# Separating the write-out and read-back of the DRAM-staged transposes: later fetches in `turn`, `attend` and `cut_p`

A Trainium2 kernel in Tile, reviewed for correctness before it was run.

## The reference

~~~python
import jax, jax.numpy as jnp
from jax import lax
import numpy as np
D_MODEL = 2048
BATCH = 1
SEQ = 256
DEPTH = 1
POOL_WIDTH = D_MODEL // 2
POOL_WINDOWS = (2, 4, 8, 16)
N_POOL_GROUPS = len(POOL_WINDOWS)
POOL_GROUP = POOL_WIDTH // N_POOL_GROUPS
N_Q_HEADS = 16
N_KV_HEADS = 4
GROUP = N_Q_HEADS // N_KV_HEADS
HEAD_DIM = D_MODEL // N_Q_HEADS
NSA_WIDTH = N_Q_HEADS * HEAD_DIM
KV_WIDTH = N_KV_HEADS * HEAD_DIM
CMP_BLOCK = 32
CMP_STRIDE = 16
CMP_HIDDEN = 2 * HEAD_DIM
SEL_BLOCK = 64
N_SEL = 16
WINDOW = 512
Q_BLOCK = 128
ROPE_THETA = 10000.0
EPS = 1e-6
NEG = -1e30
FORCE = 1e6
N_BRANCHES = 2
IN_SPLITS = (POOL_WIDTH, POOL_WIDTH, NSA_WIDTH, KV_WIDTH, KV_WIDTH, KV_WIDTH, KV_WIDTH,
             KV_WIDTH, KV_WIDTH, NSA_WIDTH, 3 * N_Q_HEADS)
D_IN = sum(IN_SPLITS)
kernel_name = "hybrid_pool_nsa_gated_block"
def rmsnorm(x, w):
    xf = x.astype(jnp.float32)
    y = xf * lax.rsqrt(jnp.mean(xf * xf, axis=-1, keepdims=True) + EPS)
    return (y * w.astype(jnp.float32)).astype(x.dtype)
def rope(x, pos):
    half = HEAD_DIM // 2
    inv = ROPE_THETA ** (-jnp.arange(half, dtype=jnp.float32) / half)
    ang = pos.astype(jnp.float32)[:, None] * inv[None, :]
    cos = jnp.cos(ang)[None, :, None, :]
    sin = jnp.sin(ang)[None, :, None, :]
    xf = x.astype(jnp.float32)
    x1, x2 = xf[..., :half], xf[..., half:]
    return jnp.concatenate([x1 * cos - x2 * sin, x2 * cos + x1 * sin], axis=-1).astype(x.dtype)
def pool_mixer(u, mix, scale):
    b, s, _ = u.shape
    ug = u.reshape(b, s, N_POOL_GROUPS, POOL_GROUP)
    uf = ug.astype(jnp.float32)
    c = jnp.pad(jnp.cumsum(uf, axis=1), ((0, 0), (1, 0), (0, 0), (0, 0)))
    t = np.arange(s)
    win = np.array(POOL_WINDOWS)
    lo = np.maximum(t[:, None] + 1 - win[None, :], 0)
    cnt = jnp.asarray(np.minimum(t[:, None] + 1, win[None, :]).astype(np.float32))
    c_lo = c[:, lo, np.arange(N_POOL_GROUPS)[None, :]]
    mean = (c[:, 1:] - c_lo) / cnt[None, :, :, None]
    pooled = (mean - uf).astype(u.dtype)
    z = jnp.einsum("bsgc,gcd->bsgd", pooled, mix).reshape(b, s, POOL_WIDTH)
    return z * scale
def compress(kraw, pe, w1, w2):
    s = kraw.shape[1]
    n_cmp = (s - CMP_BLOCK) // CMP_STRIDE + 1
    idx = np.arange(n_cmp)[:, None] * CMP_STRIDE + np.arange(CMP_BLOCK)[None, :]
    kb = kraw[:, idx] + pe[None, None, :, None, :]
    hdn = jax.nn.silu(jnp.einsum("bnlhd,ldf->bnhf", kb, w1))
    return jnp.einsum("bnhf,fe->bnhe", hdn, w2)
def nsa_attention(q, kc, vc, ks, vs, kw, vw, gates):
    b, s = q.shape[0], q.shape[1]
    n_cmp = kc.shape[1]
    n_blk = s // SEL_BLOCK
    n_sel = min(N_SEL, n_blk)
    scale = HEAD_DIM ** -0.5
    cmp_end = jnp.arange(n_cmp) * CMP_STRIDE + CMP_BLOCK - 1
    ratio = SEL_BLOCK // CMP_STRIDE
    sub = CMP_BLOCK // CMP_STRIDE
    sel_idx = (np.arange(n_blk)[:, None, None] * ratio + np.arange(ratio)[None, :, None]
               - np.arange(sub)[None, None, :]).reshape(n_blk, ratio * sub)
    sel_valid = jnp.asarray((sel_idx >= 0) & (sel_idx < n_cmp))
    sel_idx = np.clip(sel_idx, 0, n_cmp - 1)
    ks_blk = ks.reshape(b, n_blk, SEL_BLOCK, N_KV_HEADS, HEAD_DIM).transpose(0, 3, 1, 2, 4)
    vs_blk = vs.reshape(b, n_blk, SEL_BLOCK, N_KV_HEADS, HEAD_DIM).transpose(0, 3, 1, 2, 4)
    kw_pad = jnp.pad(kw, ((0, 0), (WINDOW, 0), (0, 0), (0, 0)))
    vw_pad = jnp.pad(vw, ((0, 0), (WINDOW, 0), (0, 0), (0, 0)))
    gather = jax.vmap(jax.vmap(lambda kt, ix: kt[ix]))
    jblk = jnp.arange(n_blk)
    def block(i):
        s0 = i * Q_BLOCK
        qb = lax.dynamic_slice_in_dim(q, s0, Q_BLOCK, axis=1)
        gb = lax.dynamic_slice_in_dim(gates, s0, Q_BLOCK, axis=1)
        tpos = s0 + jnp.arange(Q_BLOCK)
        sc = jnp.einsum("bqhgd,bnhd->bhgqn", qb, kc, preferred_element_type=jnp.float32) * scale
        cvalid = cmp_end[None, :] <= tpos[:, None]
        p_c = jnp.where(cvalid, jax.nn.softmax(jnp.where(cvalid, sc, NEG), axis=-1), 0.0)
        o_c = jnp.einsum("bhgqn,bnhe->bqhge", p_c.astype(vc.dtype), vc)
        imp_c = p_c.sum(axis=2)
        imp = jnp.where(sel_valid, imp_c[..., sel_idx], 0.0).sum(-1)
        jt = (tpos // SEL_BLOCK)[:, None]
        forced = (jblk[None, :] == 0) | (jblk[None, :] == jt) | (jblk[None, :] == jt - 1)
        imp = jnp.where(forced, FORCE, imp)
        imp = jnp.where(jblk[None, :] > jt, NEG, imp)
        _, top = lax.top_k(imp, n_sel)
        kg = gather(ks_blk, top)
        vg = gather(vs_blk, top)
        kpos = top[..., None] * SEL_BLOCK + jnp.arange(SEL_BLOCK)
        svalid = kpos <= tpos[None, None, :, None, None]
        ss = jnp.einsum("bqhgd,bhqnld->bhgqnl", qb, kg, preferred_element_type=jnp.float32) * scale
        ss = jnp.where(svalid[:, :, None], ss, NEG)
        p_s = jax.nn.softmax(ss.reshape(ss.shape[:4] + (-1,)), axis=-1).reshape(ss.shape)
        o_s = jnp.einsum("bhgqnl,bhqnle->bqhge", p_s.astype(vg.dtype), vg)
        kwb = lax.dynamic_slice_in_dim(kw_pad, s0, WINDOW + Q_BLOCK, axis=1)
        vwb = lax.dynamic_slice_in_dim(vw_pad, s0, WINDOW + Q_BLOCK, axis=1)
        wpos = s0 - WINDOW + jnp.arange(WINDOW + Q_BLOCK)
        diff = tpos[:, None] - wpos[None, :]
        wvalid = (diff >= 0) & (diff < WINDOW) & (wpos[None, :] >= 0)
        sw = jnp.einsum("bqhgd,bkhd->bhgqk", qb, kwb, preferred_element_type=jnp.float32) * scale
        p_w = jax.nn.softmax(jnp.where(wvalid, sw, NEG), axis=-1)
        o_w = jnp.einsum("bhgqk,bkhe->bqhge", p_w.astype(vwb.dtype), vwb)
        return gb[..., 0:1] * o_c + gb[..., 1:2] * o_s + gb[..., 2:3] * o_w
    out = lax.map(block, jnp.arange(s // Q_BLOCK))
    return out.transpose(1, 0, 2, 3, 4, 5).reshape(b, s, NSA_WIDTH)
def setup_inputs(seed: int = 0) -> dict:
    key = jax.random.key(seed)
    ks = jax.random.split(key, 20)
    f32 = jnp.float32
    nrm = lambda k, shape, fan: jax.random.normal(k, shape, f32) * (fan ** -0.5)
    L = DEPTH
    return {
        "x": jax.random.normal(ks[0], (BATCH, SEQ, D_MODEL), f32),
        "norm_w": 1.0 + 0.05 * jax.random.normal(ks[1], (L, D_MODEL), f32),
        "w_in": nrm(ks[2], (L, D_MODEL, D_IN), D_MODEL),
        "pool_mix": nrm(ks[3], (L, N_POOL_GROUPS, POOL_GROUP, POOL_GROUP), POOL_GROUP),
        "pool_scale": 1.0 + 0.1 * jax.random.normal(ks[4], (L, POOL_WIDTH), f32),
        "cmp_pe_k": 0.1 * jax.random.normal(ks[5], (L, CMP_BLOCK, HEAD_DIM), f32),
        "cmp_w1_k": nrm(ks[6], (L, CMP_BLOCK, HEAD_DIM, CMP_HIDDEN), CMP_BLOCK * HEAD_DIM),
        "cmp_w2_k": nrm(ks[7], (L, CMP_HIDDEN, HEAD_DIM), CMP_HIDDEN),
        "cmp_pe_v": 0.1 * jax.random.normal(ks[8], (L, CMP_BLOCK, HEAD_DIM), f32),
        "cmp_w1_v": nrm(ks[9], (L, CMP_BLOCK, HEAD_DIM, CMP_HIDDEN), CMP_BLOCK * HEAD_DIM),
        "cmp_w2_v": nrm(ks[10], (L, CMP_HIDDEN, HEAD_DIM), CMP_HIDDEN),
        "w_pool_out": nrm(ks[11], (L, POOL_WIDTH, D_MODEL), POOL_WIDTH),
        "w_nsa_out": nrm(ks[12], (L, NSA_WIDTH, D_MODEL), NSA_WIDTH),
        "w_merge": nrm(ks[13], (L, D_MODEL, N_BRANCHES * D_MODEL), D_MODEL),
        "b_merge": 0.01 * jax.random.normal(ks[14], (L, N_BRANCHES * D_MODEL), f32),
        "w_out": nrm(ks[15], (L, D_MODEL, D_MODEL), D_MODEL),
        "final_norm_w": 1.0 + 0.05 * jax.random.normal(ks[16], (D_MODEL,), f32),
    }
def reference(x, norm_w, w_in, pool_mix, pool_scale, cmp_pe_k, cmp_w1_k, cmp_w2_k,
              cmp_pe_v, cmp_w1_v, cmp_w2_v, w_pool_out, w_nsa_out, w_merge, b_merge,
              w_out, final_norm_w):
    b, s, _ = x.shape
    pos = jnp.arange(s)
    n_cmp = (s - CMP_BLOCK) // CMP_STRIDE + 1
    cmp_pos = jnp.arange(n_cmp) * CMP_STRIDE + CMP_BLOCK - 1
    split_at = np.cumsum(IN_SPLITS)[:-1].tolist()
    for layer in range(DEPTH):
        h = rmsnorm(x, norm_w[layer])
        proj = h @ w_in[layer]
        (u_pool, g_pool, q, kc_raw, vc_raw, k_sel, v_sel, k_win, v_win,
         g_nsa, g_br) = jnp.split(proj, split_at, axis=-1)
        y_pool = pool_mixer(u_pool, pool_mix[layer], pool_scale[layer]) * jax.nn.silu(g_pool)
        y_a = y_pool @ w_pool_out[layer]
        heads = lambda t, n: t.reshape(b, s, n, HEAD_DIM)
        qh = rope(heads(q, N_Q_HEADS), pos).reshape(b, s, N_KV_HEADS, GROUP, HEAD_DIM)
        kc = rope(compress(heads(kc_raw, N_KV_HEADS), cmp_pe_k[layer], cmp_w1_k[layer],
                           cmp_w2_k[layer]), cmp_pos)
        vc = compress(heads(vc_raw, N_KV_HEADS), cmp_pe_v[layer], cmp_w1_v[layer], cmp_w2_v[layer])
        ksh = rope(heads(k_sel, N_KV_HEADS), pos)
        kwh = rope(heads(k_win, N_KV_HEADS), pos)
        gates = jax.nn.sigmoid(g_br).reshape(b, s, N_KV_HEADS, GROUP, 3)
        o_nsa = nsa_attention(qh, kc, vc, ksh, heads(v_sel, N_KV_HEADS), kwh,
                              heads(v_win, N_KV_HEADS), gates)
        y_b = (o_nsa * jax.nn.silu(g_nsa)) @ w_nsa_out[layer]
        gm = jax.nn.sigmoid(h @ w_merge[layer] + b_merge[layer]).reshape(b, s, N_BRANCHES, D_MODEL)
        merged = gm[:, :, 0] * y_a + gm[:, :, 1] * y_b
        x = x + merged @ w_out[layer]
    return rmsnorm(x, final_norm_w)
_drawn_inputs = setup_inputs
def setup_inputs(seed=0):
    import zlib
    import numpy as np
    out = dict(_drawn_inputs(seed))
    spreads = {}
    factors = {'cmp_pe_k': 8.0,
     'cmp_w1_k': 3.357,
     'cmp_w2_k': 3.213,
     'cmp_pe_v': 7.552,
     'b_merge': 47.565}
    for name, (base, spread) in spreads.items():
        noise = np.random.default_rng([zlib.crc32(name.encode()), seed]).standard_normal(out[name].shape)
        drawn = base * np.exp(spread * noise) if base else spread * noise
        out[name] = __import__('jax').numpy.asarray(drawn.astype(out[name].dtype))
    for name, factor in factors.items():
        out[name] = (out[name] * factor).astype(out[name].dtype)
    return out
~~~

## The kernel before

This version passed the check below.

Parts that the change does not touch are left out, as marked.

~~~python
import math
from collections import deque
import numpy as np
import concourse.bass as bass
import concourse.bacc as bacc
import concourse.tile as tile
from concourse import mybir
from concourse.bass_utils import run_bass_kernel_spmd
F32 = mybir.dt.float32
F32R = mybir.dt.float32r
BF16 = mybir.dt.bfloat16
AF = mybir.ActivationFunctionType
OP = mybir.AluOpType
AX = mybir.AxisListType
PSUM = bass.MemoryType.PSUM
D = 2048
S = 256
KT = D // 128
PW = 1024
NQ, NKV, GRP, HD = 16, 4, 4, 128
KVW = NKV * HD
CB, CS, CH = 32, 16, 256
NCMP = (S - CB) // CS + 1
WINDOWS = (2, 4, 8, 16)
EPS = 1e-6
NEG = -1e30
SCALE = HD ** -0.5
NBR = 3 * NQ
# ... lines 29 to 39 left out
PCOLS = list(range(U0, U0 + PW)) + list(range(GP0, GP0 + PW)) + list(range(GB0, GB0 + NBR))
PCH = [(0, 420), (420, 840), (840, 1260), (1260, 1680), (1680, 2096)]
CONST = {}
# ... lines 43 to 48 left out
NCONST = _off + (_off % 2)
NB = 1056
# ... lines 51 to 72 left out
    t["pair"] = np.stack([g == 0, g == 1], 1).astype(np.float32)
    c, s = rot(np.arange(NCMP) * CS + CB - 1)
    c, s = np.repeat(c, NKV, 0), np.repeat(s, NKV, 0)
    pad = np.zeros((128 - NCMP * NKV, half), np.float32)
    t["ccos"] = np.concatenate([c, pad], 0)
    t["csin"] = np.concatenate([np.concatenate([-s, s], 1), np.concatenate([pad, pad], 1)], 0)
    tt = np.arange(S)
    band = np.zeros((128, 4, 384), np.float32)
    icnt = np.zeros((4, S), np.float32)
    for gi, w in enumerate(WINDOWS):
        cnt = np.minimum(tt + 1, w).astype(np.float32)
        m = ((tt[:, None] <= tt[None, :]) & (tt[:, None] > tt[None, :] - w)).astype(np.float32)
        m -= np.diag(cnt)
        band[:, gi, :256] = m[:128]
        band[:, gi, 256:] = m[128:, 128:]
        icnt[gi] = 1.0 / cnt
    t["band"] = band.reshape(128, 1536)
    t["icnt"] = np.ascontiguousarray(np.broadcast_to(icnt.reshape(1, 1024), (128, 1024)))
    return t
class Unit:
    def __init__(self, n, mm=None, pre=None, post=None):
        self.n, self.mm, self.pre, self.post = n, mm, pre, post
        self.off = 0
def units_of(kind, i):
    if kind == "mix":
        return 2
    return 4 if kind == "po" else 8
def chunk(kind, i=0):
    return [(kind, i, j) for j in range(units_of(kind, i))]
def plan():
    seq = []
    for two in zip(chunk("p", 0), chunk("p", 1)):
        seq += two
    for c in (("p", 2), ("mix", 0), ("p", 3), ("p", 4), ("kc", 0), ("vc", 0)):
        seq += chunk(*c)
    for w, pair in (("w1k", ("ks", "kw")), ("w1v", ("vs", "vw"))):
        big = chunk(pair[0]) + chunk(pair[1])
        for j, u in enumerate(chunk(w)):
            seq += big[2 * j:2 * j + 2] + [u]
    for i in range(4):
        for kind in ("q", "gn", "m", "po"):
            seq += chunk(kind, i)
    for c in (("m", 4), ("m", 5), ("no", 0), ("no", 1), ("m", 6), ("no", 2), ("m", 7), ("no", 3)):
        seq += chunk(*c)
    for i in range(4):
        seq += chunk("wo", i)
    return seq
KVCOL = {"kc": KC0, "vc": VC0, "ks": KS0, "kw": KW0, "vs": VS0, "vw": VW0}
def columns(kind, i):
    if kind == "p":
        return PCOLS[PCH[i][0]:PCH[i][1]]
    if kind in KVCOL:
        return slice(KVCOL[kind], KVCOL[kind] + KVW)
    if kind == "q":
        return slice(Q0 + i * 512, Q0 + i * 512 + 512)
    if kind == "gn":
        return slice(GN0 + i * 512, GN0 + i * 512 + 512)
    return slice(i * 512, i * 512 + 512)
def width(kind, i):
    return PCH[i][1] - PCH[i][0] if kind == "p" else 512
SOURCE = {"m": "w_merge", "po": "w_pool_out", "no": "w_nsa_out", "wo": "w_out"}
def pack_weights(a):
    packed = {}
    for kind, i, j in plan():
        if j:
            continue
        if kind == "mix":
            m = a["pool_mix"].reshape(4, 2, 128, 256).transpose(2, 0, 1, 3).reshape(128, 2, 1024)
            w = m.transpose(1, 0, 2)
        elif kind in ("w1k", "w1v"):
            w = a["cmp_w1_k" if kind == "w1k" else "cmp_w1_v"].reshape(2, 8, 2, 128, CH).transpose(1, 3, 2, 0, 4)
        else:
            w = a[SOURCE.get(kind, "w_in")]
            w = w.reshape(w.shape[-2], w.shape[-1])[:, columns(kind, i)]
            w = w.reshape(w.shape[0] // 256, 2, 128, -1).transpose(0, 2, 1, 3)
        packed[kind, i] = np.ascontiguousarray(w).reshape(w.shape[0], -1)
    return np.concatenate([packed[kind, i][j] for kind, i, j in plan()])
def body(nc, tc, d, out):
    wts, xT, xn, cst, bic, nwt, bmr, fnw = (d[k] for k in ("wts", "xT", "xn", "cst", "bic", "nwt", "bmr", "fnw"))
    sb = tc.alloc_tile_pool(name="sb", bufs=1)
    cp = tc.alloc_tile_pool(name="cp", bufs=1)
    pp = tc.alloc_tile_pool(name="pp", bufs=1, space=PSUM)
    dp = tc.alloc_tile_pool(name="dp", bufs=1, space=bass.MemoryType.DRAM)
    def blk(dt, name):
        return sb.tile([128, NB], dt, tag="B", bufs=NBLK, name=name)
    def half(dt, name):
        return sb.tile([128, 512], dt, tag="H", bufs=NHALF, name=name)
    def small(cols, name, bufs=4):
        return sb.tile([128, cols], F32, tag=f"s{cols}", bufs=bufs, name=name)
    def psum(tag, name):
        return pp.tile([128, 512], F32, tag=tag, bufs={"P": 4, "S": 2, "T": 2}[tag], name=name)
    mm, act, dve, pool = nc.tensor.matmul, nc.scalar.activation, nc.vector, nc.gpsimd
    def split(hi, lo, src, scale=None, eng=None):
        if scale is None:
            act(hi, src, AF.Copy)
            (eng or dve).tensor_tensor(lo, src, hi.bitcast(F32), op=OP.subtract)
        else:
            act(hi, src, AF.Copy, scale=scale)
            dve.scalar_tensor_tensor(lo, src, scale, hi.bitcast(F32), op0=OP.mult, op1=OP.subtract)
    def split4(parts, srcs):
        for (hi, lo), x in zip(parts, srcs):
            act(hi, x, AF.Copy)
        for (hi, lo), x in zip(parts, srcs):
            dve.tensor_tensor(lo, x, hi.bitcast(F32), op=OP.subtract)
    def mm3(o, ah, al, bh, bl, start, stop):
        mm(o, ah, bh, start=start, stop=False)
        mm(o, ah, bl, start=False, stop=False)
        mm(o, al, bh, start=False, stop=stop)
    nw = cp.tile([128, KT], F32, name="nw")
    ct = cp.tile([128, NCONST], F32, name="ct")
    def C(name):
        a, b = CONST[name]
        return ct[:, a:b]
    rstd = cp.tile([128, 2], F32, name="rstd")
    cosr = cp.tile([128, 2, 64], F32, name="cosr")
    sinr = cp.tile([128, 2, 2, 64], F32, name="sinr")
    gates = cp.tile([128, NQ, 2, 3], F32, name="gates")
    ss2 = cp.tile([128, 2, 5], F32, name="ss2")
    lanes = {k: deque() for k in "eacdwb"}
    def later(lane, gen):
        lanes[lane].append(gen)
    def advance():
        for qd in lanes.values():
            if qd:
                try:
                    next(qd[0])
                except StopIteration:
                    qd.popleft()
    def rsqrt(r, v):
        t = small(2, "rt")[:, :v.shape[1]]
        act(r, v, AF.Sqrt)
        dve.reciprocal(r, r)
        dve.tensor_tensor(t, r, r, op=OP.mult)
        dve.tensor_tensor(t, t, v, op=OP.mult)
        dve.tensor_scalar(t, t, -0.5, 1.5, op0=OP.mult, op1=OP.add)
        return t
    def turn(name, srcs, dst):
        r = blk(F32, name + "R")
        for tok, src in enumerate(srcs):
            dve.transpose(r[:, tok * 512:tok * 512 + 512].rearrange("p (b h j) -> p h b j", b=4, h=4),
                          src.rearrange("p (h b j) -> p h b j", h=4, b=4))
            if tok == 0:
                yield
        w = dp.tile([128, 1024], F32, tag="W", bufs=NTURN, name=name + "W")
        pool.dma_start(w, r[:, :1024])
        wv = w.rearrange("(a i) (k b x) -> b i k a x", a=4, k=2, b=4)
        dv = dst[:, :1024].rearrange("p (k a x) -> p k a x", k=2, a=4)
        for b in range(4):
            pool.dma_start(dv[32 * b:32 * b + 32], wv[b])
    def by_head(g):
        return g[:, :1024].rearrange("p (c h j) -> p h c j", h=4, j=32)
    xh, xl = [], []
    def x_piece(j):
        st = half(F32, f"xs{j}")
        if j == 0:
            nc.scalar.dma_start(nw, nwt)
            nc.scalar.dma_start(st[:, :256], xT[j][:, :256])
            act(small(1, "tab"), zeros[0][:, :1], AF.Copy)
            unit_load(0, 0)
            nc.sync.dma_start(st[:, 256:], xT[j][:, 256:])
            unit_load(0, 1)
            unit_load(1, 0)
            unit_load(1, 1)
        else:
            nc.sync.dma_start(st, xT[j])
        if j % 2 == 0:
            xh.append(blk(F32R, f"xh{j}"))
            xl.append(blk(F32R, f"xl{j}"))
        return st
    def x_split(j, st, k):
        kt = 2 * j + k
        o = (kt % 4) * 256
        split(xh[kt // 4][:, o:o + 256], xl[kt // 4][:, o:o + 256], st[:, k * 256:k * 256 + 256],
              scale=nw[:, kt:kt + 1])
    def xs(kt, tok):
        o = (kt % 4) * 256 + tok * 128
        return xh[kt // 4][:, o:o + 128], xl[kt // 4][:, o:o + 128]
    sq = cp.tile([128, 512], F32, name="sq")
    ones = cp.tile([128, 2], F32, name="ones")
    def x_square(j, st):
        if j == 0:
            pool.memset(ones, 1.0)
            act(sq, st, AF.Square)
        else:
            act(st, st, AF.Square)
            pool.tensor_tensor(sq, sq, st, op=OP.add)
    zeros = []
    def warm():
        z = half(BF16, "zero")
        dve.memset(z, 0.0)
        zeros.append(z)
        ps = psum("T", "warm")
        for _ in range(NWARM):
            mm(ps, z[:, :128], z, start=True, stop=True)
    def norms():
        yield
        ps = psum("T", "nrm")
        for tok in range(2):
            for k in range(2):
                o = k * 256 + tok * 128
                mm(ps[:, tok * 2:tok * 2 + 2], sq[:, o:o + 128], ones, start=k == 0, stop=k == 1)
        v = small(2, "rv")
        dve.tensor_scalar(v, ps[:, :4].rearrange("p (t c) -> p t c", t=2)[:, :, 0], 1.0 / D, EPS,
                          op0=OP.mult, op1=OP.add)
        yield
        t = rsqrt(rstd, v)
        dve.tensor_tensor(rstd, rstd, t, op=OP.mult)
        yield
    def rope_tables():
        for tok in range(2):
            r = rstd[:, tok:tok + 1]
            dve.tensor_scalar(cosr[:, tok], C("cos")[:, tok * 64:tok * 64 + 64], r, None, op0=OP.mult)
            dve.tensor_scalar(sinr[:, tok].rearrange("p a b -> p (a b)"),
                              C("sin")[:, tok * 128:tok * 128 + 128], r, None, op0=OP.mult)
        yield
    uh = [None, None]
    ul = [None, None]
    gpn = [None, None]
    mixw = []
    gpT = []
    yph, ypl = [], []
    def evac_p(i, ps):
        c0, c1 = PCH[i]
        for tok in range(2):
            r = rstd[:, tok:tok + 1]
            a, b = c0, min(c1, PW)
            if a < b:
                if uh[tok] is None:
                    uh[tok], ul[tok] = blk(F32R, f"uh{tok}"), blk(F32R, f"ul{tok}")
                split(uh[tok][:, a:b], ul[tok][:, a:b], ps[tok][:, :b - a], scale=r)
                if b < c1:
                    yield
            a, b = max(c0, PW), min(c1, 2 * PW)
            if a < b:
                if gpn[tok] is None:
                    gpn[tok] = blk(F32, f"gpn{tok}")
                act(gpn[tok][:, a - PW:b - PW], ps[tok][:, a - c0:b - c0], AF.Silu, scale=r)
            a, b = 2 * PW, c1
            if a < b:
                act(gates[:, :, tok, :], ps[tok][:, a - c0:b - c0].rearrange("p (h b) -> p h b", b=3),
                    AF.Sigmoid, scale=r)
            if tok == 0:
                yield
        if i == 2:
            later("a", pool_sums())
        if i == 4:
            later("a", pool_mix())
    plh, pll = [], []
    bt = []
    def pool_load():
        bt.extend(blk(F32, f"bt{k}") for k in range(3))
        for k, w in enumerate((1024, 512, 1024)):
            nc.sync.dma_start(bt[k][:, :w], bic[k][:, :w])
    def pool_bands():
        r1 = blk(F32R, "r1")
        r2 = blk(F32R, "r2")
        act(r1[:, :1024], bt[0][:, :1024], AF.Copy)
        act(r2[:, :512], bt[1][:, :512], AF.Copy)
        bt[:2] = [r1, r2]
        yield
    def pool_sums():
        r1, r2, ic = bt
        bt.clear()
        yield
        t = None
        for j in range(9):
            if j:
                split(plh[-1][:, o], pll[-1][:, o], t, eng=pool)
            if j == 8:
                break
            g = j // 2
            ps = psum("T", f"pp{j}")[:, :256]
            c = slice(j * 128, j * 128 + 128)
            mm(ps, uh[0][:, c], r1[:, g * 256:g * 256 + 256], start=True, stop=False)
            mm(ps, ul[0][:, c], r1[:, g * 256:g * 256 + 256], start=False, stop=False)
            mm(ps[:, 128:], uh[1][:, c], r2[:, g * 128:g * 128 + 128], start=False, stop=False)
            mm(ps[:, 128:], ul[1][:, c], r2[:, g * 128:g * 128 + 128], start=False, stop=True)
            t = half(F32, f"pt{j}")[:, :256]
            dve.tensor_tensor(t, ps, ic[:, g * 256:g * 256 + 256], op=OP.mult)
            if j % 4 == 0:
                plh.append(blk(F32R, f"plh{j}"))
                pll.append(blk(F32R, f"pll{j}"))
            o = slice((j % 4) * 256, (j % 4) * 256 + 256)
            yield
    def pool_mix():
        yield
        for k in range(2):
            gpT.append(blk(F32, f"gpT{k}"))
            yield from turn(f"gp{k}", [gpn[tok][:, k * 512:k * 512 + 512] for tok in range(2)], gpT[k])
            yield
        for _ in range(TURN - 1):
# ... lines 364 to 390 left out
    vstk = cp.tile([96, NKV, 128], F32R, name="vstk")
# ... lines 392 to 404 left out
    def evac_ck(kind, ps):
        nat = []
        for tok in range(2):
# ... lines 408 to 410 left out
            if tok == 0:
                yield
        later("c", comp_in(kind, nat))
    def comp_in(kind, nat):
        A = [blk(F32, f"{kind}A{i}") for i in range(2)]
# ... lines 416 to 479 left out
            dve.tensor_tensor(kr[:60, :128], kr[:60, :128], kr[:60, 128:256], op=OP.add)
            yield
            yield
            pt = psum("T", "ckT")
            nc.tensor.transpose(pt[:, :60], kr[:60, :128], C("ident")[:60, :60])
            pv = pt[:, :60].rearrange("p (n h) -> p h n", h=4)
            split4([kth(h, 0, 15) for h in range(4)], [pv[:, h] for h in range(4)])
            for h in range(4):
                hi, lo = kth(h, 15, 16)
                dve.memset(hi.bitcast(F32), 0.0)
                dve.memset(lo.bitcast(F32), 0.0)
            yield
        else:
            hv = half(F32, "cvh")
            hs = blk(F32, "cvs")
            hvv = hv[:, :120].rearrange("p (f n h) -> p f n h", f=2, h=4)
            act(hv[:, :120].rearrange("p (f m) -> p f m", f=2), h1, AF.Silu)
            hsv = hs[:, :768].rearrange("p (f h c n) -> p f h c n", f=2, h=4, n=16)
            dve.memset(hs[:, :768], 0.0)
            for f in range(2):
                for h in range(4):
                    dve.tensor_copy(hsv[:, f, h, :, :15], hvv[:, f, :, h][:, None, :].to_broadcast([128, 6, 15]))
            yield
            yield
            po = psum("T", "cvo")
            for h in range(4):
                for f in range(2):
                    mm(po[:96, h * 128:h * 128 + 128], hs[:, f * 384 + h * 96:f * 384 + h * 96 + 96],
                       w2[:, f * 128:f * 128 + 128], start=f == 0, stop=f == 1)
            vf = vstk.rearrange("p h e -> p (h e)")
            act(vf, po[:96], AF.Copy)
            dve.tensor_tensor(vf[32:64], po[32:64], vf[32:64].bitcast(F32), op=OP.subtract)
            yield
    def evac_k(kind, ps):
        b = 0 if kind == "ks" else 1
        rot = []
        for tok in range(2):
            rot.append(rope(ps[tok], tok, f"{kind}r{tok}"))
            if tok == 0:
                yield
        later("a", keys(kind, b, rot))
    def keys(kind, b, rot):
        yield
        g = blk(F32, f"{kind}T")
        yield from turn(kind, rot, g)
        for _ in range(2 * TURN):
            yield
        runs = [[KTt[h][:, z + 16 + b * 128:z + 400 + b * 128] for z in (0, 528)] for h in range(4)]
        split4([[runs_of(t) for t in pair] for pair in runs],
               [by_head(g)[:, h].rearrange("p (k a) j -> p k a j", k=2) for h in range(4)])
    def runs_of(t):
        return t.rearrange("p (k a j) -> p k a j", a=4, j=32)[:, ::2]
    def evac_v(kind, ps):
        b = 0 if kind == "vs" else 1
        for tok in range(2):
            t = Vt[tok, b] = blk(F32R, f"V{tok}{b}")
            split(t[:, :512], t[:, 512:1024], ps[tok], scale=rstd[:, tok:tok + 1])
            if tok == 0:
                yield
    qTt, gnT = {}, {}
    def evac_q(i, ps):
        rot = []
        for tok in range(2):
            rot.append(rope(ps[tok], tok, f"q{i}r{tok}"))
            if tok == 0:
                yield
        later("a", queries(i, rot))
    def queries(i, rot):
        yield
        qTt[i] = (blk(F32R, f"qh{i}"), blk(F32R, f"ql{i}"))
        g = blk(F32, f"qT{i}")
        yield from turn(f"q{i}", rot, g)
        for _ in range(TURN):
            yield
        split(*(x[:, :1024].rearrange("p (h c j) -> p h c j", h=4, j=32) for x in qTt[i]), by_head(g))
        for pr in range(2):
            later("b", attend(i, pr))
    def evac_gn(i, ps):
        nat = []
        for tok in range(2):
            t = half(F32, f"gn{i}{tok}")
            act(t, ps[tok], AF.Silu, scale=rstd[:, tok:tok + 1])
            nat.append(t)
        yield
        later("a", gate_t(i, nat))
    def gate_t(i, nat):
        yield
        gnT[i] = blk(F32, f"gnT{i}")
        yield from turn(f"gn{i}", nat, gnT[i])
    yTt = {}
    def attend(hk, pr):
        nm = f"{hk}{pr}"
        Cn = small(192, f"Cn{nm}", bufs=2)
        Cv = Cn.rearrange("p (i c g n) -> p i c g n", i=2, c=3, g=2)
        qh, ql = qTt[hk]
        Ss, cfs = {}, {}
        SC = ((0, 0, 272, 0, C("m0")), (1, 0, 272, 272, C("m1")), (1, 272, 528, 544, C("m0")[:, 16:]))
        def scores(g, js):
            hd = pr * 2 + g
            if g not in Ss:
                Ss[g] = blk(F32, f"S{nm}{g}")
            Sg = Ss[g]
            for j in js:
                tok, a, b, o, m = SC[j]
                ps = psum("S", f"S{nm}{g}{j}")[:, :b - a]
                qo = hd * 256 + tok * 128
                kh, kl = kth(hk, a, b)
                mm3(ps, qh[:, qo:qo + 128], ql[:, qo:qo + 128], kh, kl, True, True)
                dve.tensor_tensor(Sg[:, o:o + b - a], ps, m, op=OP.add)
        def probs(g):
            Sg = Ss[g]
            mx = small(6, f"mx{nm}{g}")
            sm = small(6, f"sm{nm}{g}")
            dve.tensor_reduce(mx[:, 1:3], Sg[:, 16:272].rearrange("p (b k) -> p b k", b=2), axis=AX.X, op=OP.max)
            t1 = Sg[:, 288:800].rearrange("p (k b c) -> p b k c", k=2, b=2)
            dve.tensor_reduce(mx[:, 4:6], t1, axis=AX.XY, op=OP.max)
            cc = Sg[:, :544].rearrange("p (i c) -> p i c", i=2)[:, :, :16]
            dve.tensor_reduce(mx.rearrange("p (i b) -> p i b", i=2)[:, :, 0], cc, axis=AX.X, op=OP.max)
            dve.tensor_scalar(mx, mx, -1e29, -SCALE, op0=OP.max, op1=OP.mult)
            cfs[g] = mx, sm
        def expo(g):
            Sg = Ss[g]
            mx, sm = cfs[g]
            for i in range(2):
                for b in range(3):
                    k = i * 3 + b
                    s = part(Sg, i, b)
                    act(s, s, AF.Exp, bias=mx[:, k:k + 1], scale=SCALE, accum_out=sm[:, k:k + 1])
        def part(Sg, i, b):
            if b == 0:
                return Sg[:, i * 272:i * 272 + 16]
            if i == 0:
                return Sg[:, b * 128 - 112:b * 128 + 16]
            return Sg[:, 288:800].rearrange("p (k b c) -> p b k c", k=2, b=2)[:, b - 1]
        def weigh(g):
            Sg, sm = Ss[g], cfs[g][1]
            dve.tensor_tensor(sm[:, 0:1], sm[:, 0:1], C("inval"), op=OP.add)
            dve.reciprocal(sm, sm)
            dve.tensor_tensor(sm, sm, gates[:, hk * 4 + pr * 2 + g].rearrange("p i b -> p (i b)"), op=OP.mult)
            for i in range(2):
                dve.tensor_scalar(Cv[:, i, :, g], part(Sg, i, 0)[:, None, :].to_broadcast([128, 3, 16]),
                                  sm[:, i * 3:i * 3 + 1], None, op0=OP.mult)
                for b in range(1, 3):
                    s = part(Sg, i, b)
                    dve.tensor_scalar(s, s, sm[:, i * 3 + b:i * 3 + b + 1], None, op0=OP.mult)
        G = {}
        def turn_p(g):
            Sg = Ss[g]
            r = blk(F32, f"R{nm}{g}")
            rv = r[:, :768].rearrange("p (b k j) -> p k b j", b=4, j=32)
            for k, o in ((0, 16), (2, 288), (4, 544)):
                dve.transpose(rv[:, k:k + 2], Sg[:, o:o + 256].rearrange("p (k b j) -> p k b j", k=2, b=4))
            n = 768
            if g:
                dve.transpose(r[:, 768:960].rearrange("p (c i j) -> p i c j", c=3, j=32),
                              Cn.rearrange("p (i c j) -> p i c j", i=2, j=32))
                n = 960
            w = dp.tile([128, 960], F32, tag="Wp", bufs=NTURN, name=f"Wp{nm}{g}")
            pool.dma_start(w[:, :n], r[:, :n])
            t = G[g] = blk(F32, f"G{nm}{g}")
            for b in range(4):
                pool.dma_start(t[32 * b:32 * b + 32, :768].rearrange("p (a x) -> p a x", a=4),
                               w[:, b * 192:b * 192 + 192].rearrange("(a i) x -> i a x", a=4))
            if g:
                for c in range(3):
                    pool.dma_start(t[32 * c:32 * c + 32, 768:1024].rearrange("p (a x) -> p a x", a=4),
                                   w[:, 768 + c * 64:832 + c * 64].rearrange("(a i) x -> i a x", a=4))
        if pr == 0:
            yield
            yield
        scores(0, (0, 1))
        yield
        scores(0, (2,))
        probs(0)
        yield
        expo(0)
        yield
        scores(1, (0, 1))
        yield
        scores(1, (2,))
        probs(1)
        yield
        weigh(0)
        expo(1)
        yield
        turn_p(0)
        yield
        weigh(1)
        yield
        turn_p(1)
        later("w", cut_p(hk, pr, G))
    def cut_p(hk, pr, G):
        nm = f"{hk}{pr}"
        for _ in range(TURN):
            yield
        P1h, P1l, P0 = blk(F32R, f"P1h{nm}"), blk(F32R, f"P1l{nm}"), blk(F32R, f"P0{nm}")
        v1h, v1l = (x[:, :1024].rearrange("p (k g q) -> p k g q", k=4, g=2) for x in (P1h, P1l))
        v0h, v0l = (P0[:, a:a + 512].rearrange("p (k g q) -> p k g q", k=2, g=2) for a in (0, 512))
        for g in range(2):
            t = G[g][:, :768].rearrange("p (a k j) -> p k a j", a=4, j=32)
            q4 = [x[:, :, g].rearrange("p k (a j) -> p k a j", j=32) for x in (v1h, v1l, v0h, v0l)]
            split(q4[0], q4[1], t[:, 2:])
            yield
            split(q4[2], q4[3], t[:, :2])
            if g == 0:
                yield
        Pc = half(F32R, f"Pc{nm}")
        Pv = Pc[:96].rearrange("p (g a i j) -> p i g a j", g=2, a=4, i=2)
        pcv = G[1][:96, 768:1024]
        for g in range(2):
            hi = Pc[:96, g * 256:g * 256 + 256]
            act(hi, pcv, AF.Copy, scale=C("pair")[:96, g:g + 1])
            dve.scalar_tensor_tensor(hi[64:96], pcv[64:96], C("pair")[64:96, g:g + 1],
                                     hi[64:96].bitcast(F32), op0=OP.mult, op1=OP.subtract)
        later("d", values(hk, pr, Pv, v0h, v0l, v1h, v1l))
    def values(hk, pr, Pv, v0h, v0l, v1h, v1l):
        nm = f"{hk}{pr}"
        yield
        yield
        po = psum("T", f"po{nm}")
        pov = po.rearrange("p (g t) -> p g t", g=2)
        hs = slice(hk * 128, hk * 128 + 128)
        hs2 = slice(512 + hk * 128, 640 + hk * 128)
        for i in range(2):
            o = pov[:, :, i * 128:i * 128 + 128]
            mm(o.rearrange("p g (a j) -> p g a j", j=32), vstk[:, hk], Pv[:, i], start=True, stop=False)
            n = 2 * (i + 1)
            vh, vl = (v0h, v0l) if i == 0 else (v1h, v1l)
            for k in range(n):
                V = Vt[k // 2, k % 2]
                mm3(o, V[:, hs], V[:, hs2], vh[:, k], vl[:, k], False, k == n - 1)
        yield
        if pr == 0:
            yTt[hk] = (blk(F32R, f"yh{hk}"), blk(F32R, f"yl{hk}"))
        t = half(F32, f"y{nm}")
        cs = slice(pr * 512, pr * 512 + 512)
        dve.tensor_tensor(t.rearrange("p (g c j) -> p g c j", g=2, j=32), po.rearrange("p (g c j) -> p g c j", g=2, j=32),
                          by_head(gnT[hk])[:, pr * 2:pr * 2 + 2], op=OP.mult)
        yield
        split(yTt[hk][0][:, cs], yTt[hk][1][:, cs], t, eng=pool)
    gm = {}
    merged = {}
    mh, ml = [], []
    bbt = {}
    def load_bias(i):
        bbt[i] = half(F32, f"bb{i}")
        nc.sync.dma_start(bbt[i], bmr[:, i * 512:i * 512 + 512].to_broadcast([128, 512]))
    def evac_m(i, ps):
        bb = bbt.pop(i)
        gm[i] = blk(F32, f"gm{i}")
        for tok in range(2):
            t = gm[i][:, tok * 512:tok * 512 + 512]
            dve.scalar_tensor_tensor(t, ps[tok], rstd[:, tok:tok + 1], bb, op0=OP.mult, op1=OP.add)
            yield
        t = gm[i][:, :1024]
        act(t, t, AF.Sigmoid)
    def evac_po(i, ps):
        g = gm.pop(i)
        for tok in range(2):
            if i % 2 == 0:
                merged[tok, i // 2] = blk(F32, f"mg{tok}{i}")
            dve.tensor_tensor(merged[tok, i // 2][:, (i % 2) * 512:(i % 2) * 512 + 512], ps[tok],
                              g[:, tok * 512:tok * 512 + 512], op=OP.mult)
            if tok == 0:
                yield
    def evac_no(i, ps):
        g = gm.pop(4 + i)
        for tok in range(2):
            t = g[:, tok * 512:tok * 512 + 512]
            m = merged[tok, i // 2][:, (i % 2) * 512:(i % 2) * 512 + 512]
            dve.tensor_tensor(t, ps[tok], t, op=OP.mult)
            pool.tensor_tensor(m, m, t, op=OP.add)
            if tok == 0:
                yield
        later("a", merge_t(i))
    def merge_t(i):
        yield
        mh.append(blk(F32R, f"mh{i}"))
        ml.append(blk(F32R, f"ml{i}"))
        o = (i % 2) * 512
        if i == 3:
            for tok in range(2):
                pt = psum("T", f"mT{i}{tok}")
                for h in range(4):
                    nc.tensor.transpose(pt[:, h * 128:h * 128 + 128],
                                        merged[tok, 1][:, o + h * 128:o + h * 128 + 128], C("ident"))
                split(*(x[i][:, :1024].rearrange("p (h t) -> p h t", h=4)[:, :, tok * 128:tok * 128 + 128]
                        for x in (mh, ml)), pt.rearrange("p (h t) -> p h t", h=4))
                if tok == 0:
                    yield
            return
        g = blk(F32, f"mT{i}")
        yield from turn(f"m{i}", [merged[tok, i // 2][:, o:o + 512] for tok in range(2)], g)
        for _ in range(2 * TURN):
            yield
        split(*(x[i][:, :1024].rearrange("p (h c j) -> p h c j", h=4, j=32) for x in (mh, ml)), by_head(g))
    fn = []
    ot = {}
    xrt = {}
    vs_ = {}
    def load_res(i):
        if not fn:
            act(small(1, "warm"), rstd[:, :1], AF.Sqrt)
            for k in range(2):
                f = blk(F32, f"fn{k}")
                nc.sync.dma_start(f[:, :1024], fnw[:, k * 1024:k * 1024 + 1024].to_broadcast([128, 1024]))
                fn.append(f)
        xrt[i] = blk(F32, f"xr{i}")
        nc.sync.dma_start(xrt[i][:, :1024].rearrange("p (t c) -> p t c", t=2),
                          xn.rearrange("(t p) c -> p t c", p=128)[:, :, i * 512:i * 512 + 512])
    def residual(i, tok, ps, a, b, eng):
        if (tok, i // 2) not in ot:
            ot[tok, i // 2] = blk(F32, f"ot{tok}{i}")
        c = slice((i % 2) * 512 + a, (i % 2) * 512 + b)
        o = ot[tok, i // 2][:, c]
        xr = xrt[i][:, tok * 512 + a:tok * 512 + b]
        k = 4 if a else i
        dve.tensor_tensor(xr, ps, xr, op=OP.add)
        def rest():
            act(ps, xr, AF.Square, accum_out=ss2[:, tok, k:k + 1])
            eng.tensor_tensor(o, xr, fn[i // 2][:, c], op=OP.mult)
        return rest
    def evac_wo(i, ps):
        rest = [residual(i, tok, ps[tok], 0, 512, pool) for tok in range(2)]
        for f in rest:
            yield
            f()
    def begin(tok, n):
        v = vs_[tok] = small(1, f"fv{tok}")
        dve.tensor_reduce(v, ss2[:, tok, :n], axis=AX.X, op=OP.add)
        dve.tensor_scalar(v, v, 1.0 / D, EPS, op0=OP.mult, op1=OP.add)
    def finish(tok, n):
        v, r = vs_[tok], small(1, f"fr{tok}")
        dve.tensor_scalar(v, ss2[:, tok, n:n + 1], 1.0 / D, v, op0=OP.mult, op1=OP.add)
        act(r, v, AF.Sqrt)
        t = small(1, f"ft{tok}")
        dve.reciprocal(r, r)
        dve.scalar_tensor_tensor(t, r, v, r, op0=OP.mult, op1=OP.mult)
        dve.tensor_scalar(t, t, -0.5, 1.5, op0=OP.mult, op1=OP.add)
# ... lines 819 to 833 left out
    def chunk_units(kind, i):
# ... lines 835 to 856 left out
        def post():
# ... lines 858 to 871 left out
            if kind in evac:
                later("e", evac[kind](i, p))
            else:
                later("e", (evac_ck if kind in ("kc", "vc") else evac_k if kind in ("ks", "kw") else evac_v)(kind, p))
        pre = {"m": load_bias, "wo": load_res}.get(kind)
        n = units_of(kind, i)
        return [Unit(2 * w, mk(j), pre if j == 2 else None, post if j == n - 1 else None) for j in range(n)]
    def w1_units(kind):
# ... lines 880 to 886 left out
        def post():
            later("c", comp_out(kind, box[0]))
        return [Unit(1024, mk(j), None, post if j == 7 else None) for j in range(8)]
    made = {}
# ... lines 891 to 905 left out
    N = len(units)
# ... lines 907 to 959 left out
    for s in range(N):
# ... lines 961 to 969 left out
        if s == 14:
            later("e", norms())
        if s == 34:
            later("c", rope_tables())
        if s == 20:
            later("a", pool_bands())
        if u.post:
            u.post()
        advance()
    assert not any(lanes.values()), "work left over"
    for p in (dp, pp, cp, sb):
        p.release()
NBLK = 46
NHALF = 8
NWARM = 8
AHEAD = 6
TURN = 4
NTURN = 4
CUT = 3
# ... lines 989 to 991 left out
def kernel(**inputs):
# ... lines 993 to 1018 left out
    d = {k: nc.dram_tensor(k, v.shape, F32, kind="ExternalInput").ap() for k, v in arrays.items()}
    out = nc.dram_tensor("out", (S, D), F32, kind="ExternalOutput").ap()
    with tile.TileContext(nc) as tc:
        with tc.manual_schedule():
            body(nc, tc, d, out)
# ... lines 1024 to 1026 left out
~~~

## The change

The kernel transposes tiles by block-transposing on VectorE, storing to a DRAM scratch tile and loading back with a permuted pattern, all on the gpsimd DMA queue. The change puts distance between each store and its loads, so that the queue does not stand waiting for a store it has just issued. `turn` gains two steps between store and fetch. In the attention path the probability fetch moves into `fetch_p`: head 0 is fetched after head 1's store, and head 1 two steps into `cut_p`.

~~~diff
--- before.py
+++ after.py
@@ -214,8 +214,10 @@
             if tok == 0:
                 yield
         w = dp.tile([128, 1024], F32, tag="W", bufs=NTURN, name=name + "W")
         pool.dma_start(w, r[:, :1024])
+        yield
+        yield
         wv = w.rearrange("(a i) (k b x) -> b i k a x", a=4, k=2, b=4)
         dv = dst[:, :1024].rearrange("p (k a x) -> p k a x", k=2, a=4)
         for b in range(4):
             pool.dma_start(dv[32 * b:32 * b + 32], wv[b])
@@ -621,9 +623,9 @@
                                   sm[:, i * 3:i * 3 + 1], None, op0=OP.mult)
                 for b in range(1, 3):
                     s = part(Sg, i, b)
                     dve.tensor_scalar(s, s, sm[:, i * 3 + b:i * 3 + b + 1], None, op0=OP.mult)
-        G = {}
+        G, W = {}, {}
         def turn_p(g):
             Sg = Ss[g]
             r = blk(F32, f"R{nm}{g}")
             rv = r[:, :768].rearrange("p (b k j) -> p k b j", b=4, j=32)
@@ -633,11 +635,13 @@
             if g:
                 dve.transpose(r[:, 768:960].rearrange("p (c i j) -> p i c j", c=3, j=32),
                               Cn.rearrange("p (i c j) -> p i c j", i=2, j=32))
                 n = 960
-            w = dp.tile([128, 960], F32, tag="Wp", bufs=NTURN, name=f"Wp{nm}{g}")
+            w = W[g] = dp.tile([128, 960], F32, tag="Wp", bufs=NTURN, name=f"Wp{nm}{g}")
             pool.dma_start(w[:, :n], r[:, :n])
-            t = G[g] = blk(F32, f"G{nm}{g}")
+        def fetch_p(g):
+            t, w = blk(F32, f"G{nm}{g}"), W[g]
+            G[g] = t
             for b in range(4):
                 pool.dma_start(t[32 * b:32 * b + 32, :768].rearrange("p (a x) -> p a x", a=4),
                                w[:, b * 192:b * 192 + 192].rearrange("(a i) x -> i a x", a=4))
             if g:
@@ -666,11 +670,15 @@
         yield
         weigh(1)
         yield
         turn_p(1)
-        later("w", cut_p(hk, pr, G))
-    def cut_p(hk, pr, G):
+        fetch_p(0)
+        later("w", cut_p(hk, pr, G, fetch_p))
+    def cut_p(hk, pr, G, fetch_p):
         nm = f"{hk}{pr}"
+        yield
+        yield
+        fetch_p(1)
         for _ in range(TURN):
             yield
         P1h, P1l, P0 = blk(F32R, f"P1h{nm}"), blk(F32R, f"P1l{nm}"), blk(F32R, f"P0{nm}")
         v1h, v1l = (x[:, :1024].rearrange("p (k g q) -> p k g q", k=4, g=2) for x in (P1h, P1l))
~~~

## The check

The check is the build for the chip, then a run in the instruction-level simulator with its race detector on. The run must end, and the outputs must be finite and agree with the reference within bounds. The ways it can end:

A. it passes
B. a data race: two accesses to the same memory (SBUF, PSUM or DRAM) that nothing orders, a PSUM bank conflict among them
C. a semaphore race: a wait that different increments can meet, or an increment or clear that is not ordered with a wait and can change what the wait sees
D. deadlock or hang: instructions wait on each other for ever, whether the build finds the cycle, the simulator stops, or the run times out
E. NaN or inf turns up in an output or on the way
F. wrong values: finite, but they differ from the reference by more than the check allows
G. a read of memory that was never written or still holds another tile's data, or an access out of bounds
H. the build refuses the kernel: no space, an operand or instruction that the hardware rules do not allow, or a check of the builder such as low-precision accumulation
I. the chip stops the program with an error

## The review, before the run

**Order within one round trip.** `w` and `W[g]` are tracked scratch tiles, so the dependency between `pool.dma_start(w[:, :n], r[:, :n])` and the later fetch is still generated. The Trainium skill's DMA page says a shared queue alone would not order the two; the completion semaphore does. Every visible call of `turn` already uses `yield from`, so the extra yields take effect. Safe.

**Closures and shapes.** `fetch_p` takes `W[g]` from its own `attend`, and `G` is filled before `cut_p` reads `G[g]` and `G[1]`. Slices are unchanged. Safe.

**DRAM slots.** **DRAM scratch.** `Wp` is allocated with `bufs=NTURN`, which is 4. Each fetch still depends on its own store, and `fetch_p(1)` comes before the next pair's second store. The visible users of `W` share lane `a` and run one at a time. Safe.

**SBUF slots.** The G tiles and the `turn` destinations are first written later, which helps. P tiles now overlap the next S tiles by a few steps. A slot wait is possible; a cycle looks unlikely but cannot be excluded with the weight code hidden.

**Step budget of the lanes.** `advance()` gives each lane one step per unit, in the order `eacdwb`. Nothing in the visible code makes a matmul unit wait for a lane, so program order alone decides whether an operand is written before it is read.

- Unit positions: q3 is 190–197, po3 ends at 217, m4 is 218–225, m5 is 226–233, no0 is 234–241.
- `queries(3)` enters lane `a` at 198 and now takes 9 steps (was 7), so `attend(3,0)` starts at 206 (was 204).
- `attend(3,0)` takes 11 steps, 206–216. `attend(3,1)` takes 9, 217–225.
- `cut_p` now takes 10 steps (was 8). `cut_p(3,0)` runs 217–226. `cut_p(3,1)`, queued at 225, cannot start until 227 and ends at 236.
- Lane `d` is served before `w`, so `values(3,1)` starts at 237. It yields at 237 and 238, issues its matmuls at 239, multiplies at 240, and reaches `split(yTt[hk][0][:, cs], yTt[hk][1][:, cs], t, eng=pool)` at 241.

The consumer is chunk `("no", 0)`, which contracts over all 16 heads. By `pack_weights`, unit 7 holds rows 1792–2047, heads 14 and 15, which are `yTt[3]` columns 512–1023. That unit is at s = 241. Its matmul must precede `u.post()`, which precedes `advance()`, so it is emitted before the split of the same s.

Before the change the same split fell at 236 (`cut_p(3,1)` 224–231, `values(3,1)` 232–236), four steps clear of the last usable step, 240. The change adds five: two from `queries`, one from the lane `w` queue and two inside the last `cut_p`.

`yTt[3]` already exists, since `values(3,0)` wrote columns 0–511 at 231. There is therefore no Python error. The matmul reads columns whose bytes were never written for this tile and, in a recycled `B` slot, still belong to an earlier tile. The late split becomes a write-after-read, so dependency tracking orders it after the read and does not repair the data.

**Other consumers.**
- `keys(kw)` ends at 94, long before `attend(0,0)` at 122.
- `merge_t(2)` ends at 280; wo0 first needs it at 286. `merge_t(3)` ends at 284, needed at 288.
- `gnT[3]` is complete by 211.
- `pool_mix` moves by four, far ahead of po0 at 130.
- `comp_in("kc")` starts at 50, and its operand is needed by w1k's first unit at 60. The body is hidden; two extra steps appear to fit.

**Numerics.** The arithmetic is unchanged.

**Least trusted place:** the final `values(3,1)` split against the last unit of no0.

Chances: A 9%, B 2%, C 1%, D 9%, E 7%, F 2%, G 66%, H 3%, I 1%.

Forecast: G

## The result

The version read memory that it had not written, or went out of bounds.

~~~text
RuntimeError: Attempt to read data for sbuf tensor yh3_6099 (id: 1014) accessed memory that's potentially conflicting with
  - P030_5897 (line 157, 
~~~

## The repair

A later version passed the same check. Against the failing version:

~~~diff
--- before.py
+++ after.py
@@ -106,19 +106,19 @@
     for c in (("p", 2), ("mix", 0), ("p", 3), ("p", 4), ("kc", 0), ("vc", 0)):
         seq += chunk(*c)
     for w, pair in (("w1k", ("ks", "kw")), ("w1v", ("vs", "vw"))):
         big = chunk(pair[0]) + chunk(pair[1])
         for j, u in enumerate(chunk(w)):
             seq += big[2 * j:2 * j + 2] + [u]
     for i in range(4):
         for kind in ("q", "gn", "m", "po"):
             seq += chunk(kind, i)
-    for c in (("m", 4), ("m", 5), ("no", 0), ("no", 1), ("m", 6), ("no", 2), ("m", 7), ("no", 3)):
+    for c in (("m", 4), ("m", 5), ("m", 6), ("no", 0), ("no", 1), ("no", 2), ("m", 7), ("no", 3)):
         seq += chunk(*c)
     for i in range(4):
         seq += chunk("wo", i)
     return seq
 KVCOL = {"kc": KC0, "vc": VC0, "ks": KS0, "kw": KW0, "vs": VS0, "vw": VW0}
 def columns(kind, i):
     if kind == "p":
         return PCOLS[PCH[i][0]:PCH[i][1]]
     if kind in KVCOL:
@@ -753,19 +753,19 @@
     def evac_no(i, ps):
         g = gm.pop(4 + i)
         for tok in range(2):
             t = g[:, tok * 512:tok * 512 + 512]
             m = merged[tok, i // 2][:, (i % 2) * 512:(i % 2) * 512 + 512]
             dve.tensor_tensor(t, ps[tok], t, op=OP.mult)
             pool.tensor_tensor(m, m, t, op=OP.add)
             if tok == 0:
                 yield
-        later("a", merge_t(i))
+        later("ac"[i % 2], merge_t(i))
     def merge_t(i):
         yield
         mh.append(blk(F32R, f"mh{i}"))
         ml.append(blk(F32R, f"ml{i}"))
         o = (i % 2) * 512
         if i == 3:
             for tok in range(2):
                 pt = psum("T", f"mT{i}{tok}")
                 for h in range(4):
~~~

## Which parts matter

Each of these was run through the same check:

- only the part of the repair at lines 115 to 115 (from `for c in (("m", 4), ("m", 5), ("no", 0), ("no", 1), ("m", 6), ("no", 2`) of the failing version: was refused by the build ("IndexError: list index out of range /   line 977, in body: u.mm(hl.pop(s)) /   line 860, in f: mm_tok(j, hl, k, tok)")
- only the part of the repair at lines 762 to 762 (from `later("a", merge_t(i))`) of the failing version: read memory that it had not written, or went out of bounds, as before

## Why

The kernel emits its work as numbered units. Each pass of `for s in range(N)` emits a unit's matmuls, then `u.post()` where there is one, then `advance()`. `advance()` gives every lane one step, in the order `eacdwb`. No visible line makes a unit wait for a lane, so an operand is ready only if its writer's step falls on a smaller `s`. The added `yield` lines moved one writer past its reader.

The failing trip counts out as follows:
- q3 is units 190–197, so `queries(3)` enters lane `a` at 198. With two more yields in `turn` it takes 9 steps and ends at 206.
- `attend(3,0)` runs 206–216 and `attend(3,1)` 217–225.
- `cut_p` now takes 10 steps. `cut_p(3,0)` runs 217–226, so `cut_p(3,1)` starts at 227 and ends at 236.
- `values(3,1)` runs 237–241. Its last step is `split(yTt[hk][0][:, cs], yTt[hk][1][:, cs], t, eng=pool)`.

By `pack_weights`, unit 7 of `("no", 0)` carries rows 1792–2047. Those are heads 14 and 15, columns 512–1023 of `yTt[3]`. That unit is number 241, so its matmuls are emitted before the split of the same `s`. In the earlier version the split fell at 236.

The tool text fits. `yh3` is created at 230 and first written at 231, columns 0–511 only, by `values(3,0)`. `P030` is the `P0` tile of `hk` 3, `pr` 0, and `values(3,0)` last reads it at 229. Its slot is therefore free for `yh3`. Columns 512–1023 still hold `P030`'s low half when the matmul reads them.

The repair has two lines, and both are needed. The new order in `plan()` puts `("m", 6)` ahead of `("no", 0)`, so no0 becomes 242–249. Its unit 7 is at 249, eight units after the split at 241. The write now precedes the read in program order and the dependency is tracked. That cures the fault and does not merely silence the check. The run with only the lane line still failed "as before", which fits, since no0 stays at 234–241 there.

The lane line has no part in the original fault. It repairs what the new order alone breaks. `merge_t` takes 13 steps for `i` below 3. With no0 ending at 249, no1 at 257 and no2 at 265, a single lane `a` runs `merge_t(0)` at 250–262, `merge_t(1)` at 263–275 and `merge_t(2)` at 276–288. `merge_t(3)` starts at 289 and appends to `mh` at 290. wo0 is 282–289, and by the same row packing its unit 6, at 288, needs `mh[3]`. This explains "IndexError: list index out of range" in the run of the order alone.

With `"ac"[i % 2]`, `merge_t(2)` runs 266–278 on `a` and `merge_t(3)` runs 282–284 on `c`. Both end before their uses at 286 and 288. The appends still come in order, at 251, 259, 267 and 283.

Some points stay open. The tool text is cut off and does not name the reading instruction, so no0's unit 7 is inferred. The matmul code that indexes `yTt` and `mh` is left out above, so those indices come from the weight packing. Removing the added yields would also restore the earlier timing, at the cost of the change's purpose.

## On a chip

It would do harm: the last unit of `("no", 0)` would multiply the output weights of heads 14 and 15 by leftover bytes, those of `P030` where it reads `yh3`, giving wrong numbers in the first 512 columns of `y_b` and from there in the output. The late split would not help, because it is emitted after the matmul and could only be ordered behind it. This rests on the emission order in the code; no chip run is shown.

## The review in hindsight

The review named the failing read and its letter. The deciding step was to treat unit numbers as the only ordering between lanes and consumers, and to add up the last head: "The change adds five: two from `queries`, one from the lane `w` queue and two inside the last `cut_p`", against a slack of four. It also saw why the failure is not a Python error: `values(3,0)` had already created `yTt[3]` and written half of it.

It could have listed candidates for the earlier tile. `P030` is last read at 229 and `yh3` is first written at 231, so that slot was one of them, though the printed code does not show which free slot is taken. Its counts for `merge_t(2)` at 280 and `merge_t(3)` at 284 hold for the failing version. The same counting, applied to the new order, explains why the repair also needs a second lane.

## What to carry to other kernels

Where work is emitted by stepping generators beside a fixed unit list, a `yield` is a schedule change: recount every producer's last step against the first unit that uses it, including the queueing behind another generator in the same lane. Dependency tracking follows emission order, so a read emitted before its write stays wrong. Check the last group with special care, and recount all lanes after moving units: here, by the count, the reorder alone put the late operand in time and starved the next consumer.
